# A change to a kernel

A Trainium2 kernel in Tile. Each change is traced through the code before it is run; then its result is given, and at the end why.

## The inputs

From the reference program:

~~~python
D_MODEL = 1024
BATCH = 1
SEQ = 1024
DEPTH = 1
D_MIX = D_MODEL
GDN_HEADS = 4
GDN_HEAD_DIM = 128
GDN_WIDTH = GDN_HEADS * GDN_HEAD_DIM
POOL_WINDOWS = (2, 4, 8, 16)
POOL_GROUPS = len(POOL_WINDOWS)
POOL_WIDTH = D_MIX - GDN_WIDTH
POOL_GROUP_DIM = POOL_WIDTH // POOL_GROUPS
CONV_K = 4
CHUNK = 64
D_FF = ((8 * D_MODEL // 3 + 255) // 256) * 256
D_IN = 4 * GDN_WIDTH + 2 * GDN_HEADS + POOL_WIDTH
N_MOD = 9
EPS = 1e-6
kernel_name = "hybrid_gdn_pool_macaron_adaln"
_drawn_inputs = setup_inputs
def setup_inputs(seed: int = 0) -> dict:
    key = jax.random.key(seed)
    ks = jax.random.split(key, 24)
    f32 = jnp.float32
    L, D = DEPTH, D_MODEL
    def nrm(k, shape, scale):
        return jax.random.normal(k, shape, f32) * scale
    def gain(k, shape):
        return 1.0 + 0.02 * jax.random.normal(k, shape, f32)
    dt = jnp.exp(jax.random.uniform(ks[11], (L, GDN_HEADS), f32, np.log(1e-3), np.log(1e-1)))
    return {
        "x": nrm(ks[0], (BATCH, SEQ, D), 1.0),
        "c": nrm(ks[1], (BATCH, D), 1.0),
        "w_ada": nrm(ks[2], (L, D, N_MOD * D), 0.5 * D ** -0.5),
        "b_ada": nrm(ks[3], (L, N_MOD * D), 0.01),
        "norm_ffn1": gain(ks[4], (L, D)),
        "ffn1_gate": nrm(ks[5], (L, D, D_FF), D ** -0.5),
        "ffn1_up": nrm(ks[6], (L, D, D_FF), D ** -0.5),
        "ffn1_down": nrm(ks[7], (L, D_FF, D), D_FF ** -0.5),
        "norm_mix": gain(ks[8], (L, D)),
        "w_in": nrm(ks[9], (L, D, D_IN), D ** -0.5),
        "conv_w": nrm(ks[10], (L, CONV_K, 3 * GDN_WIDTH), CONV_K ** -0.5),
        "a_log": jnp.log(jax.random.uniform(ks[12], (L, GDN_HEADS), f32, 1.0, 16.0)),
        "dt_bias": dt + jnp.log(-jnp.expm1(-dt)),
        "gdn_norm": gain(ks[13], (L, GDN_HEAD_DIM)),
        "pool_w": nrm(ks[14], (L, POOL_GROUPS, POOL_GROUP_DIM, POOL_GROUP_DIM), POOL_GROUP_DIM ** -0.5),
        "pool_scale": gain(ks[15], (L, POOL_WIDTH)),
        "w_out": nrm(ks[16], (L, D_MIX, D), D_MIX ** -0.5),
        "norm_ffn2": gain(ks[17], (L, D)),
        "ffn2_gate": nrm(ks[18], (L, D, D_FF), D ** -0.5),
        "ffn2_up": nrm(ks[19], (L, D, D_FF), D ** -0.5),
        "ffn2_down": nrm(ks[20], (L, D_FF, D), D_FF ** -0.5),
        "final_norm": gain(ks[21], (D,)),
    }
def setup_inputs(seed=0):
    import zlib
    import numpy as np
    out = dict(_drawn_inputs(seed))
    spreads = {}
    factors = {'b_ada': 5.518,
     'norm_ffn1': 8.0,
     'norm_mix': 8.0,
     'a_log': 2.745,
     'gdn_norm': 38.744,
     'pool_scale': 28.714,
     'norm_ffn2': 40.699,
     'final_norm': 7.84}
    for name, (base, spread) in spreads.items():
        noise = np.random.default_rng([zlib.crc32(name.encode()), seed]).standard_normal(out[name].shape)
        drawn = base * np.exp(spread * noise) if base else spread * noise
        out[name] = __import__('jax').numpy.asarray(drawn.astype(out[name].dtype))
    for name, factor in factors.items():
        out[name] = (out[name] * factor).astype(out[name].dtype)
    return out
~~~

## The kernel

This version passes the check below.

~~~python
from contextlib import ExitStack
import concourse.bass as bass
import concourse.tile as tile
from concourse import mybir
from concourse._compat import with_exitstack
from concourse.masks import make_identity
F32 = mybir.dt.float32
F32R = mybir.dt.float32r
AF = mybir.ActivationFunctionType
ALU = mybir.AluOpType
AX = mybir.AxisListType
P = 128
D = 1024
T = 1024
HT = 512
KT = D // P
DFF = 2816
NH = 4
NBH = 4
EPS = 1e-6
GROUPS = [(0, 4), (4, 4), (8, 4), (12, 4), (16, 3), (19, 3)]
WINDOWS = (2, 4, 8, 16)
@with_exitstack
def hybrid_layer_kernel(
    ctx: ExitStack,
    tc: tile.TileContext,
    x, c, w_ada, b_ada, norm_ffn1, ffn1_gate, ffn1_up, ffn1_down, norm_mix, w_in, conv_w,
    a_log, dt_bias, gdn_norm, pool_w, pool_scale, w_out, norm_ffn2, ffn2_gate, ffn2_up,
    ffn2_down, final_norm, out,
):
    nc = tc.nc
    V, S, G, PE = nc.vector, nc.scalar, nc.gpsimd, nc.tensor
    uid = [0]
    def nm(s):
        uid[0] += 1
        return f"{s}_{uid[0]}"
    const = ctx.enter_context(tc.tile_pool(name="const", bufs=1))
    apool = ctx.enter_context(tc.tile_pool(name="apool", bufs=1))
    hpool = ctx.enter_context(tc.tile_pool(name="hpool", bufs=1))
    gpool = ctx.enter_context(tc.tile_pool(name="gpool", bufs=1))
    rawp = ctx.enter_context(tc.tile_pool(name="rawp", bufs=4))
    splitp = ctx.enter_context(tc.tile_pool(name="splitp", bufs=6))
    work = ctx.enter_context(tc.tile_pool(name="work", bufs=2))
    small = ctx.enter_context(tc.tile_pool(name="small", bufs=4))
    psum = ctx.enter_context(tc.tile_pool(name="psum", bufs=2, space=bass.MemoryType.PSUM))
    dram = ctx.enter_context(tc.tile_pool(name="dram", bufs=1, space=bass.MemoryType.DRAM))
    def bank(tag="mm"):
        bufs = {"mm": 2, "aux": 3, "rec": 1, "po": 2}[tag]
        return psum.tile([P, HT], F32, tag=tag, bufs=bufs, name=nm(tag))
    def pm():
        return work.tile([P, HT], F32, tag="pm", bufs=4, name=nm("pm"))
    def cvt(n=HT):
        return work.tile([P, n], F32, tag="cv", bufs=4, padded_shape=[P, 528], name=nm("cv"))
    def gtile(i, dt=F32):
        return gpool.tile([P, HT], dt, tag=f"G{i}", name=nm(f"G{i}"))
    def atile(i):
        return apool.tile([P, HT], F32, tag=f"A{i}", name=nm(f"A{i}"))
    def htile(k, h):
        return hpool.tile([P, 2, HT], F32R, tag=f"H{k}_{h}", name=nm(f"H{k}_{h}"))
    def cst(shape, name):
        return const.tile(shape, F32, tag=name, name=name)
    ident = cst([P, P], "ident")
    make_identity(nc, ident)
    ones = cst([P, P], "ones")
    G.memset(ones, 1.0)
    mgt = cst([P, P], "mgt")
    G.affine_select(out=mgt, in_=ones, pattern=[[-1, P]], compare_op=ALU.is_gt, fill=0.0, base=0, channel_multiplier=1)
    mle = cst([P, P], "mle")
    G.affine_select(out=mle, in_=ones, pattern=[[1, P]], compare_op=ALU.is_ge, fill=0.0, base=0, channel_multiplier=-1)
    LEVELS = [16, 32, 64]
    lmask = cst([P, 3, P], "lmask")
    V.memset(lmask, 0.0)
    for i, s in enumerate(LEVELS):
        nb = P // (2 * s)
        v = lmask[:, i].rearrange("p (b two s) -> p b two s", two=2, s=s)[:, :, 0, :]
        o = ones.rearrange("p (b two s) -> p b two s", two=2, s=s)[:, :, 0, :]
        G.affine_select(out=v, in_=o, pattern=[[-2 * s, nb], [0, s]], compare_op=ALU.is_ge, fill=0.0, base=-s, channel_multiplier=1)
        G.affine_select(out=v, in_=v, pattern=[[2 * s, nb], [0, s]], compare_op=ALU.is_ge, fill=0.0, base=2 * s - 1, channel_multiplier=-1)
    ratio = cst([P, 4, 16], "ratio")
    V.memset(ratio, 1.0)
    for g, w in enumerate(WINDOWS):
        for t in range(w - 1):
            V.memset(ratio[:, g, t : t + 1], float(w) / (t + 1))
    epsc = cst([P, 1], "epsc")
    V.memset(epsc, EPS)
    neghalf = cst([P, 8], "neghalf")
    V.memset(neghalf, -0.5)
    crow = gtile(0)[0:8, 0:P]
    nc.sync.dma_start(out=crow, in_=c.rearrange("a (k p) -> (a k) p", p=P))
    xs = {}
    xv = x.rearrange("a (n p) d -> p (a n) d", p=P)
    A = {}
    def load_x(h):
        for n in range(4):
            if h == 0:
                t = hpool.tile([P, D], F32, tag=f"H{n}_1", name=nm("x"))
                nc.sync.dma_start(out=t, in_=xv[:, n])
                xs[h, n] = (t[:, 0:HT], t[:, HT:D])
            else:
                t = (gtile(8 + 2 * n), gtile(9 + 2 * n))
                for b in range(2):
                    nc.sync.dma_start(out=t[b], in_=xv[:, 4 + n, b * HT : (b + 1) * HT])
                xs[h, n] = t
    load_x(0)
    rows = gtile(2)[:, 0:P]
    rows2 = gtile(3)[0:48, 0:P]
    for lo, hi, v in ((0, 72, b_ada), (72, 80, norm_ffn1), (80, 88, norm_mix), (88, 96, norm_ffn2), (96, 100, pool_scale)):
        nc.gpsimd.dma_start(out=rows[lo:hi], in_=v.rearrange("a (k p) -> (a k) p", p=P))
    nc.gpsimd.dma_start(out=rows[100:101], in_=gdn_norm)
    nc.gpsimd.dma_start(out=rows2, in_=conv_w.rearrange("a j (k p) -> (a j k) p", p=P))
    cols = cst([P, 101], "cols")
    ccols = cst([P, 48], "ccols")
    cs = cst([P, 8], "cs")
    ps = bank("po")
    PE.transpose(ps[:, 0:8], crow, ident[0:8, 0:8])
    S.activation(cs, ps[:, 0:8], AF.Silu)
    ps = bank("po")
    PE.transpose(ps[:, 0:101], rows[0:101, :], ident[0:101, 0:101])
    PE.transpose(ps[:, 128:176], rows2, ident[0:48, 0:48])
    V.tensor_copy(cols, ps[:, 0:101])
    V.tensor_copy(ccols, ps[:, 128:176])
    def transpose_x(h):
        ss = small.tile([P, 2, 4], F32, tag="xss", bufs=2, name=nm("xss"))
        for n in range(4):
            for b in range(2):
                junk = cvt()
                if h == 0:
                    V.tensor_tensor_reduce(out=junk, in0=xs[h, n][b], in1=xs[h, n][b], scale=1.0, scalar=0.0, op0=ALU.mult, op1=ALU.add, accum_out=ss[:, b, n : n + 1])
                else:
                    S.activation(junk, xs[h, n][b], AF.Square, accum_out=ss[:, b, n : n + 1])
        rx = small.tile([P, 4], F32, tag="rx", bufs=2, name=nm("rx"))
        V.tensor_tensor(rx, ss[:, 0], ss[:, 1], op=ALU.add)
        S.activation(rx, rx, AF.Sqrt, bias=epsc, scale=1.0 / D)
        V.reciprocal(rx, rx)
        diag = cvt()
        for n in range(4):
            V.tensor_scalar(diag[:, n * P : (n + 1) * P], ident, rx[:, n : n + 1], None, op0=ALU.mult)
        for d in range(KT):
            ps = bank("aux")
            for n in range(4):
                PE.transpose(ps[:, n * P : (n + 1) * P], xs[h, n][d // 4][:, (d % 4) * P : (d % 4 + 1) * P], ident)
            A[d, h] = atile(d + 8 * h)
            S.copy(A[d, h], ps)
        ps = bank("aux")
        PE.matmul(ps, lhsT=ones, rhs=diag, start=True, stop=True)
        R = work.tile([P, HT], F32, tag="U", bufs=4, name=nm("R"))
        S.copy(R, ps)
        return R
    mod = [cst([P, 8], f"mod{j}") for j in range(9)]
    acol = [cst([P, 8], f"acol{i}") for i in range(3)]
    wav = w_ada.rearrange("a (k p) m -> p (a k) m", p=P)
    def ada_quarter(q):
        acc = work.tile([P, 2, 256], F32, tag="U", bufs=4, name=nm("ada"))
        tiles = []
        for i in range(4):
            t = hpool.tile([P, 2, 2, 256], F32, tag=f"H{4 + i}_{q % 2}", name=nm("adah"))
            for k in range(2):
                nc.sync.dma_start(out=t[:, k], in_=w_ada.rearrange("a (k p) (j m) -> p (a k) j m", p=P, m=D)[:, 2 * i + k, 0:2, q * 256 : (q + 1) * 256])
            tiles.append(t)
        for k in range(KT):
            raw = tiles[k // 2][:, k % 2]
            if k == 0:
                V.tensor_scalar(acc, raw, cs[:, 0:1], None, op0=ALU.mult)
            else:
                V.scalar_tensor_tensor(acc, raw, cs[:, k : k + 1], acc, op0=ALU.mult, op1=ALU.add)
        ps = bank("aux")
        for j in range(2):
            for i in range(2):
                PE.transpose(ps[:, (2 * j + i) * P : (2 * j + i + 1) * P], acc[:, j, i * P : (i + 1) * P], ident)
        red = small.tile([P, 4], F32, tag="red", name=nm("red"))
        V.tensor_reduce(red, ps.rearrange("p (m k) -> p m k", k=P), axis=AX.X, op=ALU.add)
        for j in range(2):
            sl = slice(q * 2, q * 2 + 2)
            V.tensor_tensor(mod[j][:, sl], red[:, 2 * j : 2 * j + 2], cols[:, j * 8 + q * 2 : j * 8 + q * 2 + 2], op=ALU.add)
        V.scalar_tensor_tensor(acol[0][:, sl], mod[1][:, sl], 1.0, cols[:, 72 + q * 2 : 74 + q * 2], op0=ALU.add, op1=ALU.mult)
    def ada_chunk(j, ch):
        m0 = j * D + ch * 512
        acc = work.tile([P, HT], F32, tag="U", bufs=4, name=nm("ada"))
        for k in range(KT):
            raw = rawp.tile([P, HT], F32, tag="raw", name=nm("adaw"))
            nc.sync.dma_start(out=raw, in_=wav[:, k, m0 : m0 + 512])
            if k == 0:
                V.tensor_scalar(acc, raw, cs[:, 0:1], None, op0=ALU.mult)
            else:
                V.scalar_tensor_tensor(acc, raw, cs[:, k : k + 1], acc, op0=ALU.mult, op1=ALU.add)
        ps = bank("aux")
        for i in range(4):
            PE.transpose(ps[:, i * P : (i + 1) * P], acc[:, i * P : (i + 1) * P], ident)
        red = small.tile([P, 4], F32, tag="red", name=nm("red"))
        V.tensor_reduce(red, ps.rearrange("p (m k) -> p m k", k=P), axis=AX.X, op=ALU.add)
        V.tensor_tensor(mod[j][:, ch * 4 : ch * 4 + 4], red, cols[:, j * 8 + ch * 4 : j * 8 + ch * 4 + 4], op=ALU.add)
    fg = [cst([P, 8], f"fg{i}") for i in range(2)]
    def make_acol(i, ch):
        sl = slice(ch * 4, ch * 4 + 4)
        V.scalar_tensor_tensor(acol[i][:, sl], mod[3 * i + 1][:, sl], 1.0, cols[:, 72 + 8 * i + ch * 4 : 76 + 8 * i + ch * 4], op0=ALU.add, op1=ALU.mult)
    def wunit(src):
        n = src.shape[1]
        raw = rawp.tile([P, 4, P], F32, tag="raw", name=nm("raw"))
        nc.sync.dma_start(out=raw[:, :n], in_=src)
        ws = splitp.tile([P, 2, 4, P], F32R, tag="split", name=nm("split"))
        S.copy(ws[:, 0, :n], raw[:, :n])
        V.tensor_tensor(ws[:, 1, :n], raw[:, :n], ws[:, 0, :n].bitcast(F32), op=ALU.subtract)
        return ws
    def wcol(w, j, off=0):
        v = w.rearrange("a (k p) f -> p (a k) f", p=P)
        return [wunit(v[:, 4 * u : 4 * u + 4, off + j * P : off + (j + 1) * P]) for u in range(2)]
    def mm3(ps, ws, j, mv, first, last):
        PE.matmul(ps, lhsT=ws[:, 0, j], rhs=mv[0], start=first, stop=False)
        PE.matmul(ps, lhsT=ws[:, 0, j], rhs=mv[1], start=False, stop=False)
        PE.matmul(ps, lhsT=ws[:, 1, j], rhs=mv[0], start=False, stop=last)
    def hi_lo(dst, src):
        S.copy(dst[0], src)
        V.tensor_tensor(dst[1], src, dst[0].bitcast(F32), op=ALU.subtract)
    H = {}
    def norm_scale(acc):
        ps = bank("aux")
        PE.matmul(ps, lhsT=ones, rhs=acc, start=True, stop=True)
        R = work.tile([P, HT], F32, tag="U", bufs=4, name=nm("R"))
        S.activation(R, ps, AF.Sqrt, bias=epsc, scale=1.0 / D)
        V.reciprocal(R, R)
        return R
    def modulate(h, R, i, src, ks=range(KT)):
        for k in ks:
            xn = pm()
            a, b = acol[i][:, k : k + 1], mod[3 * i][:, k : k + 1]
            V.scalar_tensor_tensor(xn, src[k, h], a, R, op0=ALU.mult, op1=ALU.mult)
            ht = htile(k, h)
            H[k, h] = ht
            S.activation(ht[:, 0], xn, AF.Identity, bias=b)
            V.scalar_tensor_tensor(ht[:, 1], xn, b, ht[:, 0].bitcast(F32), op0=ALU.add, op1=ALU.subtract)
    def sq_add(acc, src, first):
        if first:
            S.activation(acc, src, AF.Square)
        else:
            sq = cvt()
            S.activation(sq, src, AF.Square)
            G.tensor_tensor(acc, acc, sq, op=ALU.add)
    def new_acc():
        return work.tile([P, HT], F32, tag="U", bufs=4, name=nm("acc"))
    def proj(ps, units, h):
        for k in range(KT):
            mm3(ps, units[k // 4], k % 4, (H[k, h][:, 0], H[k, h][:, 1]), k == 0, k == KT - 1)
    def ffn(wg, wu, wd, gate, hooks, after_half, kt_outer=False):
        wdv = wd.rearrange("a (f p) d -> p (a f) d", p=P)
        def silu(ps):
            s = cvt()
            S.activation(s, ps, AF.Silu)
            return s
        def glu(i, h, ps, s):
            g32 = pm()
            V.tensor_tensor(g32, ps, s, op=ALU.mult)
            gts[i, h] = (gtile(4 * i + 2 * h, F32R), gtile(4 * i + 2 * h + 1, F32R))
            hi_lo(gts[i, h], g32)
        for gi, (f0, nf) in enumerate(GROUPS):
            gts = {}
            i0 = 0
            if gi == 0 and kt_outer:
                for f in range(2):
                    for h in range(2):
                        glu(f, h, pss[f, 1, h], silu(pss[f, 0, h]))
                i0 = 2
            elif gi == 0:
                ug, uu, ug1 = wcol(wg, f0), wcol(wu, f0), wcol(wg, f0 + 1)
                s = {}
                for h in range(2):
                    for i, u in ((0, ug), (None, uu), (1, ug1)):
                        ps = bank()
                        proj(ps, u, h)
                        if i is None:
                            glu(0, h, ps, s[0, h])
                        else:
                            s[i, h] = silu(ps)
                uu1 = wcol(wu, f0 + 1)
                for h in range(2):
                    ps = bank()
                    proj(ps, uu1, h)
                    glu(1, h, ps, s[1, h])
                i0 = 2
            for i in range(i0, nf):
                for hk in hooks.get(f0 + i, ()):
                    hk()
                ug, uu = wcol(wg, f0 + i), wcol(wu, f0 + i)
                s = []
                for h in range(2):
                    ps = bank()
                    proj(ps, ug, h)
                    s.append(silu(ps))
                for h in range(2):
                    ps = bank()
                    proj(ps, uu, h)
                    glu(i, h, ps, s[h])
            last = gi == len(GROUPS) - 1
            def down(u, d, h):
                ps = bank()
                for i in range(nf):
                    mm3(ps, u, i, gts[i, h], i == 0, i == nf - 1)
                V.scalar_tensor_tensor(A[d, h], ps, gate[:, d : d + 1], A[d, h], op0=ALU.mult, op1=ALU.add)
            if not last:
                for d in range(KT):
                    u = wunit(wdv[:, f0 : f0 + nf, d * P : (d + 1) * P])
                    for h in range(2):
                        down(u, d, h)
            else:
                for h in range(2):
                    st = after_half[0](h)
                    for d in range(KT):
                        u = wunit(wdv[:, f0 : f0 + nf, d * P : (d + 1) * P])
                        down(u, d, h)
                        after_half[1](h, d, st)
                    after_half[2](h, st)
    def make_fg(i, j):
        V.tensor_scalar(fg[i], mod[j], 0.5, None, op0=ALU.mult)
    def w0_units(u):
        return [[wunit(w.rearrange("a (k p) f -> p (a k) f", p=P)[:, 4 * u : 4 * u + 4, f * P : (f + 1) * P]) for w in (ffn1_gate, ffn1_up)] for f in range(2)]
    def first_mm(h, ks):
        for k in ks:
            for f in range(2):
                for m in range(2):
                    mm3(pss[f, m, h], w0[f][m], k % 4, (H[k, h][:, 0], H[k, h][:, 1]), k == 0, k == KT - 1)
    pss = {(f, m, 0): bank("po" if f else "mm") for f in range(2) for m in range(2)}
    R0 = transpose_x(0)
    ada_quarter(0)
    w0 = w0_units(0)
    modulate(0, R0, 0, A, range(0, 2))
    first_mm(0, range(0, 2))
    ada_quarter(1)
    modulate(0, R0, 0, A, range(2, 4))
    load_x(1)
    first_mm(0, range(2, 4))
    R1 = transpose_x(1)
    modulate(1, R1, 0, A, range(0, 4))
    ada_quarter(2)
    ada_quarter(3)
    for f in range(2):
        for m in range(2):
            pss[f, m, 1] = bank("rec" if f + m == 2 else "aux")
    first_mm(1, range(0, 4))
    w0 = w0_units(1)
    modulate(0, R0, 0, A, range(4, 8))
    first_mm(0, range(4, 8))
    modulate(1, R1, 0, A, range(4, 8))
    first_mm(1, range(4, 8))
    hooks1 = {}
    seq = [(j, ch) for j in (2, 4, 3, 5, 7, 6, 8) for ch in range(2)]
    for i, (j, ch) in enumerate(seq):
        hooks1[2 + i] = [lambda j=j, ch=ch: ada_chunk(j, ch)]
    hooks1[3].append(lambda: make_fg(0, 2))
    hooks1[8] += [lambda: make_acol(1, 0), lambda: make_acol(1, 1)]
    hooks1[14] += [lambda: make_acol(2, 0), lambda: make_acol(2, 1)]
    hooks1[15].append(lambda: make_fg(1, 8))
    park = {}
    def mid1(h, d, acc):
        sq_add(acc, A[d, h], d == 0)
        park[d, h] = dram.tile([P, HT], F32, tag=f"park{d}_{h}", name=nm("park"))
        G.dma_start(out=park[d, h], in_=A[d, h])
    def end1(i):
        def f(h, acc):
            modulate(h, norm_scale(acc), i, A)
        return f
    ffn(
        ffn1_gate, ffn1_up, ffn1_down, fg[0],
        hooks1,
        (lambda h: new_acc(), mid1, end1(1)), kt_outer=True,
    )
    wba = cst([P, KT, 8], "wba")
    nc.sync.dma_start(out=wba, in_=w_in.rearrange("a (k p) f -> p (a k) f", p=P)[:, :, 2048:2056])
    wbs = const.tile([P, KT, 16], F32R, tag="wbs", name="wbs")
    S.copy(wbs[:, :, 0:8], wba)
    V.tensor_tensor(wbs[:, :, 8:16], wba, wbs[:, :, 0:8].bitcast(F32), op=ALU.subtract)
    dtb = cst([P, 4], "dtb")
    nc.sync.dma_start(out=dtb, in_=dt_bias.partition_broadcast(P).rearrange("p a h -> p (a h)"))
    alg = cst([P, 4], "alg")
    nc.sync.dma_start(out=alg, in_=a_log.partition_broadcast(P).rearrange("p a h -> p (a h)"))
    pw = cst([P, 4, P], "pw")
    nc.sync.dma_start(out=pw, in_=pool_w.rearrange("a g i o -> i (a g) o"))
    bas = {}
    def proj_ba(h):
        ps = bank()
        for k in range(KT):
            PE.matmul(ps[0:16], lhsT=wbs[:, k], rhs=H[k, h][:, 0], start=(k == 0), stop=False)
            PE.matmul(ps[0:16], lhsT=wbs[:, k], rhs=H[k, h][:, 1], start=False, stop=(k == KT - 1))
        bas[h] = gtile(14 + h)
        S.copy(bas[h][0:16], ps[0:16])
    beta = cst([P, NH, 8], "beta")
    gg = cst([P, NH, 8], "gg")
    ex = cst([P, 3, NH, 8], "ex")
    def gates():
        ps = bank("aux")
        for n in range(8):
            PE.transpose(ps[:, n * 16 : n * 16 + 16], bas[n // 4][0:16, (n % 4) * P : (n % 4 + 1) * P], ident[0:16, 0:16])
        gt = pm()
        off = [192]
        sb = gt[:, 0:128].rearrange("p (n j) -> p n j", j=16)
        V.tensor_copy(sb, ps[:, 0:128].rearrange("p (n j) -> p n j", j=16))
        bt = gt[:, 128:192].rearrange("p (n j) -> p n j", j=8)
        V.tensor_tensor(bt, sb[:, :, 0:8], sb[:, :, 8:16], op=ALU.add)
        bv = bt[:, :, 0:4].rearrange("p n h -> p h n")
        av = bt[:, :, 4:8].rearrange("p n h -> p h n")
        def t32():
            off[0] += 32
            return gt[:, off[0] - 32 : off[0]].rearrange("p (h n) -> p h n", n=8)
        e = t32()
        S.activation(beta, bv, AF.Sigmoid)
        xx = t32()
        V.tensor_tensor(xx, av, dtb.unsqueeze(2).broadcast_to([P, NH, 8]), op=ALU.add)
        ax = t32()
        V.scalar_tensor_tensor(ax, xx, -1.0, xx, op0=ALU.mult, op1=ALU.max)
        nea = gt[:, 400:404]
        S.activation(e, ax, AF.Exp, scale=-1.0)
        S.activation(nea, alg, AF.Exp)
        s1, s2, pl = t32(), t32(), t32()
        V.tensor_scalar(s2, e, 2.0, None, op0=ALU.add)
        V.reciprocal(s2, s2)
        V.tensor_tensor(s1, e, s2, op=ALU.mult)
        V.tensor_tensor(s2, s1, s1, op=ALU.mult)
        V.tensor_scalar(pl, s2, 2.0 / 17, None, op0=ALU.mult)
        for kk in (15, 13, 11, 9, 7, 5, 3):
            V.scalar_tensor_tensor(pl, pl, 2.0 / kk, s2, op0=ALU.add, op1=ALU.mult)
        V.scalar_tensor_tensor(pl, pl, 2.0, s1, op0=ALU.add, op1=ALU.mult)
        V.tensor_scalar(xx, xx, 0.0, None, op0=ALU.max)
        V.tensor_tensor(xx, xx, pl, op=ALU.add)
        V.tensor_scalar(nea, nea, -1.0, None, op0=ALU.mult)
        V.tensor_tensor(gg, xx, nea.unsqueeze(2).broadcast_to([P, NH, 8]), op=ALU.mult)
        ps = bank("aux")
        gv = gg.rearrange("p h n -> p (h n)")
        for i, m in enumerate((mle, mgt, ones)):
            PE.matmul(ps[:, i * 32 : i * 32 + 32], lhsT=m, rhs=gv, start=True, stop=True)
        S.activation(ex.rearrange("p i h n -> p (i h n)"), ps[:, 0:96], AF.Exp)
    qk = {}
    carry = cst([P, 12, 3], "carry")
    pcarry = cst([P, 4, 16], "pcarry")
    def conv_tile(ps, ct, h, dst):
        cv = cvt(528)
        if h == 0:
            V.memset(cv[:, 13:16], 0.0)
            S.copy(carry[:, ct], ps[:, 509:512])
        else:
            S.copy(cv[:, 13:16], carry[:, ct])
        S.copy(cv[:, 16:528], ps)
        acc = cvt()
        V.tensor_scalar(acc, cv[:, 16:528], ccols[:, 36 + ct : 37 + ct], None, op0=ALU.mult)
        for j in range(3):
            V.scalar_tensor_tensor(acc, cv[:, 13 + j : 525 + j], ccols[:, j * 12 + ct : j * 12 + ct + 1], acc, op0=ALU.mult, op1=ALU.add)
        S.activation(dst, acc, AF.Silu)
    def qkv_dst(hd, which, h):
        if which < 2:
            t = atile(4 * (hd % 3) + 2 * which + h)
        else:
            t = gtile(12 + h)
        qk[hd, which, h] = t
        return t
    def proj_qkv(hd, first=False):
        order = [0, 1, 2]
        if first:
            us = [wcol(w_in, 4 * w + hd) for w in order]
            for h in range(2):
                for w in order:
                    ps = bank()
                    proj(ps, us[w], h)
                    conv_tile(ps, 4 * w + hd, h, qkv_dst(hd, w, h))
                proj_ba(h)
        else:
            for w in order:
                u = wcol(w_in, 4 * w + hd)
                for h in range(2):
                    ps = bank()
                    proj(ps, u, h)
                    conv_tile(ps, 4 * w + hd, h, qkv_dst(hd, w, h))
    zs = {}
    def proj_z(hd):
        u = wcol(w_in, 12 + hd)
        for h in range(2):
            ps = bank()
            proj(ps, u, h)
            zs[hd, h] = work.tile([P, HT], F32, tag="zs", bufs=4, name=nm("zs"))
            S.activation(zs[hd, h], ps, AF.Silu)
    mix = {}
    b4 = [P, NBH, P]
    def v4(t):
        return t.rearrange("p (n j) -> p n j", n=NBH)
    def bc_cols(cl):
        return cl.unsqueeze(2).broadcast_to(b4)
    def bc_mask(m):
        return m.unsqueeze(1).broadcast_to(b4)
    def blk(t, n):
        return t[:, n * P : (n + 1) * P]
    def sm(shape, tag, bufs=3):
        return work.tile(shape, F32, tag=tag, bufs=bufs, name=nm(tag))
    def full(t):
        return t.rearrange("(n x) -> n x", x=16512)[:, 0:16384].rearrange("n (p c) -> p n c", c=P)
    def diag_blocks(t):
        return t.rearrange("(m y) -> m y", y=2064)[:, 0:2048].rearrange("m (r c) -> m r c", c=P)[:, :, 0:16]
    ones16 = ones[0:64, 0:16].unsqueeze(1).broadcast_to([64, 16, 16])
    XD = {}
    zt = cvt()
    V.memset(zt, 0.0)
    for par in range(2):
        for h in range(2):
            XD[par, h] = dram.tile([4 * 16512], F32, tag=f"xd{par}{h}", name=f"xd{par}{h}")
            G.dma_start(out=full(XD[par, h]), in_=v4(zt))
    def gdn_base(hd, sts):
        ub, xb, tb = (pm()[0:64, 0:256].rearrange("p (r c) -> p r c", c=16) for _ in range(3))
        for h in range(2):
            ud = dram.tile([4 * 16512], F32, tag=f"ud{h}", bufs=2, name=nm("ud"))
            nc.sync.dma_start(out=full(ud), in_=v4(sts[h]["U"]))
            dv = diag_blocks(ud)
            nc.sync.dma_start(out=ub[32 * h : 32 * h + 32], in_=dv)
        G.affine_select(out=xb, in_=ones16, pattern=[[1, 16], [-1, 16]], compare_op=ALU.is_equal, fill=0.0, base=0, channel_multiplier=0)
        for j in range(15, 0, -1):
            shp = [64, j, 16 - j]
            t = tb[:, 0:j, j:16]
            V.tensor_tensor(t, ub[:, 0:j, j : j + 1].broadcast_to(shp), xb[:, j : j + 1, j:16].broadcast_to(shp), op=ALU.mult)
            V.tensor_tensor(xb[:, 0:j, j:16], xb[:, 0:j, j:16], t, op=ALU.subtract)
        for h in range(2):
            dv = diag_blocks(XD[hd % 2, h])
            nc.sync.dma_start(out=dv, in_=xb[32 * h : 32 * h + 32])
            X = gset(hd, 2, h)
            nc.sync.dma_start(out=v4(X), in_=full(XD[hd % 2, h]))
            sts[h]["X"] = X
    def gdn_levels(hd, h, st):
        U, X = st["U"], st["X"]
        for i in range(4, 7):
            XT = pm()
            if i < 6:
                V.transpose(XT, X)
            else:
                ps = bank("aux")
                for n in range(4):
                    PE.transpose(blk(ps, n), blk(X, n), ident)
                S.copy(XT, ps)
            ps = bank("aux")
            for n in range(4):
                PE.matmul(blk(ps, n), lhsT=blk(U, n), rhs=blk(XT, n), start=True, stop=True)
            W = pm()
            V.tensor_tensor(v4(W), v4(ps), bc_mask(lmask[:, i - 4]), op=ALU.mult)
            psx = bank("aux")
            for n in range(4):
                PE.matmul(blk(psx, n), lhsT=blk(W, n), rhs=blk(X, n), start=True, stop=True)
            V.tensor_tensor(X, X, psx, op=ALU.subtract)
    def gdn_pre(hd, h):
        q, k, v = (qk[hd, w, h] for w in range(3))
        ns = slice(4 * h, 4 * h + 4)
        st = {}
        rhs = pm()
        G.tensor_tensor(v4(rhs), bc_mask(mle), bc_cols(gg[:, hd, ns]), op=ALU.mult)
        ps = bank("aux")
        PE.matmul(ps, lhsT=mgt, rhs=rhs, start=True, stop=True)
        dec = pm()
        S.activation(dec, ps, AF.Exp)
        G.affine_select(out=v4(dec), in_=v4(dec), pattern=[[0, NBH], [1, P]], compare_op=ALU.is_ge, fill=0.0, base=0, channel_multiplier=-1)
        ss = sm([P, 8], "ss", 4)
        junk = sm([P, P], "junk", 1)
        ktok = gset(hd, 0, h)
        ps = bank("aux")
        for n in range(4):
            PE.transpose(blk(ps, n), blk(k, n), ident)
        S.copy(ktok, ps)
        for n in range(4):
            S.activation(junk, blk(ktok, n), AF.Square, accum_out=ss[:, n : n + 1])
        ps = bank("aux")
        for n in range(4):
            PE.transpose(blk(ps, n), blk(q, n), ident)
        for n in range(4):
            S.activation(junk, blk(ps, n), AF.Square, accum_out=ss[:, 4 + n : 5 + n])
        V.tensor_scalar(ss, ss, EPS, None, op0=ALU.add)
        r = sm([P, 8], "r", 4)
        G.tensor_tensor(r, ss, neghalf, op=ALU.pow)
        sq = sm([P, 4], "sq", 4)
        V.tensor_tensor(sq, ss[:, 0:4], r[:, 0:4], op=ALU.mult)
        w = sm([P, 4], "w", 4)
        V.tensor_tensor(w, r[:, 0:4], r[:, 0:4], op=ALU.mult)
        V.tensor_tensor(w, w, beta[:, hd, ns], op=ALU.mult)
        nw = sm([P, 4], "nw", 4)
        V.tensor_scalar(nw, w, -1.0, None, op0=ALU.mult)
        nwe = sm([P, 4], "nwe", 4)
        V.tensor_tensor(nwe, nw, ex[:, 1, hd, ns], op=ALU.mult)
        rq2 = sm([P, 4], "rq2", 4)
        rq = sm([P, 4], "rq", 4)
        V.tensor_scalar(rq, r[:, 4:8], P ** -0.5, None, op0=ALU.mult)
        V.tensor_tensor(rq2, rq, rq, op=ALU.mult)
        vp = gset(hd, 1, h)
        ps = bank("aux")
        for n in range(4):
            PE.transpose(blk(ps, n), blk(v, n), ident)
        V.tensor_tensor(v4(vp), v4(ps), bc_cols(sq), op=ALU.mult)
        psk = bank("aux")
        for n in range(4):
            PE.matmul(blk(psk, n), lhsT=blk(k, n), rhs=blk(k, n), start=True, stop=True)
        dw = pm()
        V.tensor_tensor(v4(dw), v4(dec), bc_cols(w), op=ALU.mult)
        U = sm([P, HT], "U", 4)
        V.tensor_tensor(U, psk, dw, op=ALU.mult)
        psq = bank("aux")
        for n in range(4):
            PE.matmul(blk(psq, n), lhsT=blk(k, n), rhs=blk(q, n), start=True, stop=True)
        pt = gset(hd, 3, h)
        V.tensor_tensor(pt, psq, dec, op=ALU.mult)
        st.update(q=q, k=k, ktok=ktok, vp=vp, pt=pt, U=U, nw=nw, nwe=nwe, rq=rq, rq2=rq2)
        return st
    def gset(hd, i, h):
        j = 2 * i + h
        if hd % 2 == 0:
            return atile(12 + j) if j < 4 else gtile(j - 4)
        return gtile(4 + j)
    state = {}
    def gdn_rec(hd, h, st):
        if h == 0:
            s0 = sm([P, P], "S", 2)
            V.memset(s0, 0.0)
            state[hd] = s0
        po1, po2 = bank("po"), bank("po")
        ns = slice(4 * h, 4 * h + 4)
        for n in range(4):
            g = 4 * h + n
            s0 = state[hd]
            ps = bank("rec")
            PE.matmul(blk(ps, 0), lhsT=blk(st["k"], n), rhs=s0, start=True, stop=True)
            R = sm([P, P], "Rr", 2)
            V.scalar_tensor_tensor(R, blk(ps, 0), ex[:, 0, hd, g : g + 1], blk(st["vp"], n), op0=ALU.mult, op1=ALU.subtract)
            PE.matmul(blk(po1, n), lhsT=blk(st["q"], n), rhs=s0, start=True, stop=True)
            PE.matmul(blk(ps, 1), lhsT=blk(st["X"], n), rhs=R, start=True, stop=True)
            v3 = sm([P, P], "v3", 2)
            V.tensor_scalar(v3, blk(ps, 1), st["nwe"][:, n : n + 1], None, op0=ALU.mult)
            v2 = sm([P, P], "v2", 2)
            S.mul(v2, blk(ps, 1), st["nw"][:, n : n + 1])
            PE.matmul(blk(ps, 2), lhsT=blk(st["ktok"], n), rhs=v3, start=True, stop=True)
            s1 = sm([P, P], "S", 2)
            V.scalar_tensor_tensor(s1, s0, ex[:, 2, hd, g : g + 1], blk(ps, 2), op0=ALU.mult, op1=ALU.add)
            PE.matmul(blk(po2, n), lhsT=blk(st["pt"], n), rhs=v2, start=True, stop=True)
            state[hd] = s1
        o = st["vp"]
        V.tensor_tensor(v4(o), v4(po1), bc_cols(ex[:, 0, hd, ns]), op=ALU.mult)
        V.tensor_tensor(o, o, po2, op=ALU.add)
        oss = sm([P, 4], "oss", 2)
        junk = sm([P, P], "junk", 1)
        for n in range(4):
            S.activation(junk, blk(o, n), AF.Square, accum_out=oss[:, n : n + 1])
        sc = sm([P, 4], "sc", 2)
        V.scalar_tensor_tensor(sc, oss, 1.0 / P, st["rq2"], op0=ALU.mult, op1=ALU.mult)
        V.tensor_scalar(sc, sc, EPS, None, op0=ALU.add)
        G.tensor_tensor(sc, sc, neghalf[:, 0:4], op=ALU.pow)
        V.tensor_tensor(sc, sc, st["rq"], op=ALU.mult)
        V.tensor_tensor(v4(o), v4(o), bc_cols(sc), op=ALU.mult)
        ps = po1
        for n in range(4):
            PE.transpose(blk(ps, n), blk(o, n), ident)
        mix[hd, h] = gtile(14 + h) if hd == 0 else atile(2 + 2 * hd + h)
        V.scalar_tensor_tensor(mix[hd, h], ps, cols[:, 100:101], zs[hd, h], op0=ALU.mult, op1=ALU.mult)
    def gdn_head(hd):
        sts = [gdn_pre(hd, h) for h in range(2)]
        gdn_base(hd, sts)
        return sts
    def gdn_tail(hd, sts):
        for h in range(2):
            gdn_levels(hd, h, sts[h])
        proj_z(hd)
        for h in range(2):
            gdn_rec(hd, h, sts[h])
    def pool_groups():
        pend = []
        def finish():
            g, h, po = pend.pop()
            ps = bank()
            PE.matmul(ps, lhsT=pw[:, g], rhs=po, start=True, stop=True)
            mix[4 + g, h] = gtile(h) if g == 3 else atile(10 + 2 * g + h)
            S.mul(mix[4 + g, h], ps, cols[:, 96 + g : 97 + g])
        for g in range(4):
            w = WINDOWS[g]
            u = wcol(w_in, 16 + g, 8)
            for h in range(2):
                ps = bank()
                proj(ps, u, h)
                p = cvt(528)
                if h == 0:
                    V.memset(p[:, 0:16], 0.0)
                    S.copy(pcarry[:, g], ps[:, 496:512])
                else:
                    S.copy(p[:, 0:16], pcarry[:, g])
                S.copy(p[:, 16:528], ps)
                if pend:
                    finish()
                ab = [cvt(528), cvt(528)]
                cur, sh, lo = p, 1, 0
                for lev in range(g + 1):
                    nxt = ab[lev % 2]
                    lo += sh
                    G.tensor_tensor(nxt[:, lo:528], cur[:, lo:528], cur[:, lo - sh : 528 - sh], op=ALU.add)
                    cur = nxt
                    sh *= 2
                if h == 0:
                    V.tensor_tensor(cur[:, 16:32], cur[:, 16:32], ratio[:, g], op=ALU.mult)
                po = ab[(g + 1) % 2][:, 16:528]
                V.scalar_tensor_tensor(po, cur[:, 16:528], 1.0 / w, p[:, 16:528], op0=ALU.mult, op1=ALU.subtract)
                pend.append((g, h, po))
        finish()
    proj_qkv(0, first=True)
    gates()
    gs = {0: gdn_head(0)}
    proj_qkv(1)
    for hd in range(NH):
        if hd + 1 < NH:
            gs[hd + 1] = gdn_head(hd + 1)
        gdn_tail(hd, gs[hd])
        if hd + 2 < NH:
            proj_qkv(hd + 2)
    pool_groups()
    mixs = {}
    def mix_split(k, h):
        t = htile(k, h)
        hi_lo((t[:, 0], t[:, 1]), mix[k, h])
        mixs[k, h] = (t[:, 0], t[:, 1])
    for h in range(2):
        for k in (4, 5, 6, 7, 0, 1, 2):
            mix_split(k, h)
    acc = new_acc()
    tmp = {}
    wov = w_out.rearrange("a (k p) f -> p (a k) f", p=P)
    for d in range(KT):
        tmp[d] = gtile((2, 3, 12, 13, 0, 1, 14, 15)[d])
        G.dma_start(out=tmp[d], in_=park[d, 0])
    for d in range(KT):
        u = wcol(w_out, d)
        ps = bank()
        order = [4, 5, 6, 7, 0, 1, 2]
        for i, k in enumerate(order):
            mm3(ps, u[k // 4], k % 4, mixs[k, 0], i == 0, i == len(order) - 1)
        V.scalar_tensor_tensor(tmp[d], ps, mod[5][:, d : d + 1], tmp[d], op0=ALU.mult, op1=ALU.add)
    mix_split(3, 0)
    for d in range(KT):
        u = wunit(wov[:, 3:4, d * P : (d + 1) * P])
        ps = bank()
        mm3(ps, u, 0, mixs[3, 0], True, True)
        A[d, 0] = atile((4, 5, 6, 7, 12, 13, 14, 15)[d])
        V.scalar_tensor_tensor(A[d, 0], ps, mod[5][:, d : d + 1], tmp[d], op0=ALU.mult, op1=ALU.add)
        sq_add(acc, A[d, 0], d == 0)
    mix_split(3, 1)
    modulate(0, norm_scale(acc), 2, A)
    acc = new_acc()
    for d in range(KT):
        A[d, 1] = atile((0, 1, 2, 3, 10, 11, 8, 9)[d])
        G.dma_start(out=A[d, 1], in_=park[d, 1])
    for d in range(KT):
        u = wcol(w_out, d)
        ps = bank()
        for k in range(KT):
            mm3(ps, u[k // 4], k % 4, mixs[k, 1], k == 0, k == KT - 1)
        V.scalar_tensor_tensor(A[d, 1], ps, mod[5][:, d : d + 1], A[d, 1], op0=ALU.mult, op1=ALU.add)
        sq_add(acc, A[d, 1], d == 0)
    modulate(1, norm_scale(acc), 2, A)
    fn = []
    for b in range(2):
        fn.append(work.tile([P, HT], F32, tag="zs", bufs=4, name=nm("fn")))
        nc.sync.dma_start(out=fn[b], in_=final_norm[b * HT : (b + 1) * HT].partition_broadcast(P))
    outv = out.rearrange("a (n p) d -> p (a n) d", p=P)
    def final(h, st):
        for n in range(4):
            pss = [bank("po"), bank("po")]
            ssq = sm([P, 2], "fss", 2)
            junk = cvt()
            for b in range(2):
                for i in range(4):
                    PE.transpose(blk(pss[b], i), blk(A[4 * b + i, h], n), ident)
                S.activation(junk, pss[b], AF.Square, accum_out=ssq[:, b : b + 1])
            r = sm([P, 1], "fr", 2)
            V.tensor_tensor(r, ssq[:, 0:1], ssq[:, 1:2], op=ALU.add)
            S.activation(r, r, AF.Sqrt, bias=epsc, scale=1.0 / D)
            V.reciprocal(r, r)
            for b in range(2):
                o = pm()
                V.scalar_tensor_tensor(o, pss[b], r, fn[b], op0=ALU.mult, op1=ALU.mult)
                G.dma_start(out=outv[:, 4 * h + n, b * HT : (b + 1) * HT], in_=o)
    ffn(ffn2_gate, ffn2_up, ffn2_down, fg[1], {}, (lambda h: None, lambda h, d, st: None, final))
_INS = ['x', 'c', 'w_ada', 'b_ada', 'norm_ffn1', 'ffn1_gate', 'ffn1_up', 'ffn1_down', 'norm_mix', 'w_in', 'conv_w',
        'a_log', 'dt_bias', 'gdn_norm', 'pool_w', 'pool_scale', 'w_out', 'norm_ffn2', 'ffn2_gate', 'ffn2_up',
        'ffn2_down', 'final_norm']
def kernel(**inputs):
    import numpy as _np
    import concourse.bacc as _bacc
    from concourse.bass_utils import run_bass_kernel_spmd as _run
    nc = _bacc.Bacc("TRN2", target_bir_lowering=False, num_devices=1)
    arrays, args = {}, []
    for name in _INS:
        a = _np.ascontiguousarray(inputs[name])
        arrays[f"in_{name}"] = a
        args.append(nc.dram_tensor(f"in_{name}", a.shape, mybir.dt.from_np(a.dtype), kind="ExternalInput").ap())
    args.append(nc.dram_tensor("out_0", (1, T, D), F32, kind="ExternalOutput").ap())
    with tile.TileContext(nc) as tc:
        hybrid_layer_kernel(tc, *args)
    r = _run(nc, [arrays], core_ids=[0])
    return r.results[0]["out_0"]
~~~

## The check

Each version is built for the chip and then run in the instruction-level simulator with its race detector on. The run must end, and the outputs must be finite and agree with the reference within bounds. A version can fail by a data race, a semaphore race, a deadlock, NaN or inf, wrong values, a read of memory that it has not written, or a refusal by the build. The simulator fills memory that was never written with NaN and refuses most reads of bytes that still belong to an earlier tile. Tile gives a tile its slot at its first write; tiles of one tag take their slots in the order in which the code first writes them, while other ready work may be reordered; a deadlock over slots is found when the kernel is built.

## Change 1, to the kernel above

~~~diff
--- before.py
+++ after.py
@@ -29,7 +29,17 @@
     ffn2_down, final_norm, out,
 ):
     nc = tc.nc
-    V, S, G, PE = nc.vector, nc.scalar, nc.gpsimd, nc.tensor
+    pinned = set()
+    class Pin:
+        def __init__(self, engine, key):
+            self.engine, self.key = engine, key
+        def __getattr__(self, name):
+            f = getattr(self.engine, name)
+            def g(*args, **kwargs):
+                ins = f(*args, **kwargs)
+                return tc.keep_in_program_order(ins) if self.key in pinned else ins
+            return g
+    V, S, G, PE = Pin(nc.vector, "V"), Pin(nc.scalar, "S"), nc.gpsimd, Pin(nc.tensor, "PE")
     uid = [0]
     def nm(s):
         uid[0] += 1
@@ -153,7 +163,7 @@
         acc = work.tile([P, 2, 256], F32, tag="U", bufs=4, name=nm("ada"))
         tiles = []
         for i in range(4):
-            t = hpool.tile([P, 2, 2, 256], F32, tag=f"H{4 + i}_{q % 2}", name=nm("adah"))
+            t = hpool.tile([P, 2, 2, 256], F32, tag=f"H{4 + i}_{q // 3}", name=nm("adah"))
             for k in range(2):
                 nc.sync.dma_start(out=t[:, k], in_=w_ada.rearrange("a (k p) (j m) -> p (a k) j m", p=P, m=D)[:, 2 * i + k, 0:2, q * 256 : (q + 1) * 256])
             tiles.append(t)
@@ -220,6 +230,10 @@
         V.reciprocal(R, R)
         return R
     def modulate(h, R, i, src, ks=range(KT)):
+        pend = []
+        def low():
+            xn, b, ht = pend.pop(0)
+            V.scalar_tensor_tensor(ht[:, 1], xn, b, ht[:, 0].bitcast(F32), op0=ALU.add, op1=ALU.subtract)
         for k in ks:
             xn = pm()
             a, b = acol[i][:, k : k + 1], mod[3 * i][:, k : k + 1]
@@ -227,7 +241,11 @@
             ht = htile(k, h)
             H[k, h] = ht
             S.activation(ht[:, 0], xn, AF.Identity, bias=b)
-            V.scalar_tensor_tensor(ht[:, 1], xn, b, ht[:, 0].bitcast(F32), op0=ALU.add, op1=ALU.subtract)
+            pend.append((xn, b, ht))
+            if len(pend) > 2:
+                low()
+        while pend:
+            low()
     def sq_add(acc, src, first):
         if first:
             S.activation(acc, src, AF.Square)
@@ -255,9 +273,15 @@
             gts = {}
             i0 = 0
             if gi == 0 and kt_outer:
-                for f in range(2):
-                    for h in range(2):
-                        glu(f, h, pss[f, 1, h], silu(pss[f, 0, h]))
+                s1 = []
+                for h in range(2):
+                    glu(0, h, pss[0, 1, h], silu(pss[0, 0, h]))
+                    s1.append(silu(pss[1, 0, h]))
+                uu1 = wcol(wu, f0 + 1)
+                for h in range(2):
+                    ps = bank()
+                    proj(ps, uu1, h)
+                    glu(1, h, ps, s1[h])
                 i0 = 2
             elif gi == 0:
                 ug, uu, ug1 = wcol(wg, f0), wcol(wu, f0), wcol(wg, f0 + 1)
@@ -310,14 +334,15 @@
                     after_half[2](h, st)
     def make_fg(i, j):
         V.tensor_scalar(fg[i], mod[j], 0.5, None, op0=ALU.mult)
+    first = ((0, 0, ffn1_gate), (0, 1, ffn1_up), (1, 0, ffn1_gate))
     def w0_units(u):
-        return [[wunit(w.rearrange("a (k p) f -> p (a k) f", p=P)[:, 4 * u : 4 * u + 4, f * P : (f + 1) * P]) for w in (ffn1_gate, ffn1_up)] for f in range(2)]
+        return {(f, m): wunit(w.rearrange("a (k p) f -> p (a k) f", p=P)[:, 4 * u : 4 * u + 4, f * P : (f + 1) * P]) for f, m, w in first}
     def first_mm(h, ks):
         for k in ks:
-            for f in range(2):
-                for m in range(2):
-                    mm3(pss[f, m, h], w0[f][m], k % 4, (H[k, h][:, 0], H[k, h][:, 1]), k == 0, k == KT - 1)
-    pss = {(f, m, 0): bank("po" if f else "mm") for f in range(2) for m in range(2)}
+            for f, m, _ in first:
+                mm3(pss[f, m, h], w0[f, m], k % 4, (H[k, h][:, 0], H[k, h][:, 1]), k == 0, k == KT - 1)
+    pinned.add("V")
+    pss = {(0, 0, 0): bank("mm"), (0, 1, 0): bank("mm"), (1, 0, 0): bank("po"), (0, 0, 1): bank("po"), (0, 1, 1): bank("rec")}
     R0 = transpose_x(0)
     ada_quarter(0)
     w0 = w0_units(0)
@@ -328,18 +353,18 @@
     load_x(1)
     first_mm(0, range(2, 4))
     R1 = transpose_x(1)
+    pss[1, 0, 1] = bank("aux")
     modulate(1, R1, 0, A, range(0, 4))
     ada_quarter(2)
+    first_mm(1, range(0, 4))
+    modulate(0, R0, 0, A, range(4, 6))
     ada_quarter(3)
-    for f in range(2):
-        for m in range(2):
-            pss[f, m, 1] = bank("rec" if f + m == 2 else "aux")
-    first_mm(1, range(0, 4))
+    modulate(0, R0, 0, A, range(6, 8))
     w0 = w0_units(1)
-    modulate(0, R0, 0, A, range(4, 8))
     first_mm(0, range(4, 8))
     modulate(1, R1, 0, A, range(4, 8))
     first_mm(1, range(4, 8))
+    pinned.clear()
     hooks1 = {}
     seq = [(j, ch) for j in (2, 4, 3, 5, 7, 6, 8) for ch in range(2)]
     for i, (j, ch) in enumerate(seq):
~~~

### Trace

1. The hunks, in order.
 - `Pin` wraps `nc.vector`, `nc.scalar` and `nc.tensor`. A call goes through `tc.keep_in_program_order` while its key is in `pinned`.
 - `ada_quarter` changes its hpool tag from `H{4+i}_{q % 2}` to `H{4+i}_{q // 3}`.
 - `modulate` defers the low-half write by up to two trips (tags `pm`, `H{k}_{h}`).
 - The `kt_outer` branch of `ffn` uses three early accumulators per half and recomputes the second up column through `uu1` (tags `cv`, `mm`, `split`, `raw`).
 - `w0_units` and `first_mm` iterate over `first`, with dict keys `(f, m)`.
 - `pss` is spread as two `mm`, two `po`, one `rec` and one `aux`.
 - The prologue moves `first_mm(1, range(0, 4))` and splits `modulate(0, R0, 0, A, range(4, 8))` around `ada_quarter(3)`. `pinned.clear()` follows.

2. `Pin`. `__getattr__` fires only for names other than `engine` and `key`, which are instance attributes, so there is no recursion. With `pinned` empty, `g` returns `ins` unchanged. Only "V" is ever added, so S and PE stay as before. `make_identity(nc, ident)` takes `nc`, not the wrapper. No call site uses a V return value. The body of `keep_in_program_order` is not printed; by its name it orders the pinned vector instructions as traced. Can that order deadlock? It cannot if running every instruction in program order never needs a slot whose holder is read later. Slots of one tag go out in code order, so the earliest unscheduled instruction would then always be able to run. The next steps count live tiles in program order.

3. Tag `H4_0` (and `H5_0` to `H7_0`), one slot each. First writers in code order are quarter 0, quarter 1, quarter 2, then `htile(4, 0)`. Quarter 0's last readers are the V multiply-adds over `tiles[k // 2][:, k % 2]`, all traced before quarter 1's DMA; likewise for 1 and 2. The call `modulate(0, R0, 0, A, range(4, 6))` comes after `ada_quarter(2)`, whose loop has read all four tiles. Quarter 3 has `q // 3 = 1`, so it takes `H4_1` to `H7_1`, not yet used: `load_x(0)` took `H0_1` to `H3_1`. `modulate(1, R1, 0, A, range(4, 8))` takes `H4_1` to `H7_1` after quarter 3's reads. Each tile is 2·2·256·4 = 4096 bytes, equal to `[P, 2, HT]`. Serial order holds.

4. Are the modulation columns written before they are read? Quarter q writes columns 2q and 2q+1 of `mod[0]`, `mod[1]` and `acol[0]`. `range(0, 2)` follows quarter 0; `range(2, 4)` and half 1's `range(0, 4)` follow quarter 1. `range(4, 6)` follows quarter 2, which wrote columns 4 and 5. `range(6, 8)` follows quarter 3, which wrote 6 and 7. Half 1's `range(4, 8)` is later still. No column is read early.

5. The deferral in `modulate`, eight trips. Trips 0 and 1 leave `pend` at 1 and 2. Trip 2 allocates a third `pm`, reaches length 3, and `low` pops trip 0. Trip 3 again starts with two live and makes three. After trip 7 two remain and the `while` drains them. Three live is within `bufs=4`. For two trips `range(4, 6)` both drain at the end. The popped tuple carries its own `xn`, `b` and `ht`, so `xn` from trip k pairs with column k. `ht[:, 0]` is written by `S.activation` before the popped read. `mm3` reads `H[k, h][:, 1]` only after the function returns, so both halves are written. The later callers run the same counts unpinned; `R` stays live for the whole function in tag `U`.

6. Tag `U`, four slots. R0 lives from `transpose_x(0)` to `range(6, 8)`, R1 to the last `modulate`, and an `ada` accumulator comes and goes: at most three. Tag `cv` in `transpose_x`: junk tiles end at their own write, and `diag` ends at its matmul. `red` has four slots and is read inside its quarter. `xss` and `rx` have two each for two calls. The pinned serial order therefore never overflows these.

7. PSUM. The total stays 2+3+1+2 = 8 banks. The two early `po` tiles are read by `S.activation(cs, ...)` and the copies into `cols` and `ccols` before `first_mm`. Then `po` holds `(1,0,0)` and `(0,0,1)`, `mm` holds `(0,0,0)` and `(0,1,0)`, and `rec` holds `(0,1,1)`. `pss[1, 0, 1] = bank("aux")` is created before quarter 2 but first written in `first_mm(1, range(0, 4))`, after quarter 2's transposes. It pins one of three `aux` slots; quarter 3 and later `ada_chunk` calls use the other two, one at a time.

8. Does a `first_mm` start flag clear another open group? The Trainium skill's PSUM page says such a flag clears its whole bank over the quadrants written. Each of the six groups has its own `[P, HT]` tile of 512·4 = 2048 bytes, a whole bank, so transposes and other groups cannot touch it. Start is at k=0 and stop at k=7. For half 0 the calls give k 0,1 then 2,3 then 4..7; for half 1, 0..3 then 4..7. Each k appears once.

9. `w0` and tag `split`, six slots. `w0_units(0)` makes three, `w0_units(1)` three more. The first three are last read in `first_mm(1, range(0, 4))`, before `w0_units(1)`. The lookup `w0[f, m]` matches keys `(0,0)`, `(0,1)`, `(1,0)`, and `k % 4` with u=1 for k 4..7 selects the right rows. `uu1` then adds two tiles; the slots of the first trio are free. The outer name `first` is shadowed by parameters in `mm3`, `sq_add` and `proj_qkv`, so those keep their meaning.

10. The `ffn` branch. h=0: `glu(0, 0, pss[0,1,0], silu(pss[0,0,0]))`, then `s1[0]` from `pss[1,0,0]`; h=1 likewise from `po`, `rec`, `aux`. Live `cv`: at most two of four in program order, `s1[0]` with the current silu, then `s1[0]` with `s1[1]`. Both `mm` banks have been read when `proj(ps, uu1, 0)` wants one. `wcol(wu, f0 + 1)` is up column 1, over all eight k with all sixteen `H` tiles written, so `glu(1, h, ps, s1[h])` equals the removed `pss[1, 1, h]` product. `gts[0, h]` take G0 to G3 and `gts[1, h]` G4 to G7; x half 1 sits in G8 to G15. `(1, 1)` is not referenced anywhere else; `final` has a local `pss`.

11. Added operands: the moved vector operations are the same instructions on the same SBUF or PSUM operands, with at most one PSUM input in `V.tensor_tensor(g32, ps, s)`. Nothing new reaches GpSimd or a DMA.

12. Weighing: no place above leads to a fault. The riskiest new access is `htile(4, 0)` taking the slot that three ada quarters share under a pinned vector order; the position of `range(4, 6)` after `ada_quarter(2)`, whose reads are all traced first, closes it. The remaining doubt is the unprinted `keep_in_program_order`. The forecast is a pass.

Verdict before the run: it passes the check (chance of passing: 88 in 100).

### Result

The version passed the check.

## Why change 1 passed

A near version deadlocked:

~~~text
DeadlockException: Deadlock detected!
Tile adaw_177_844 (needed by I-845, InstDMACopy from kernel.py::191) is waiting for a slot of tag 'raw' of pool 'rawp' (bufs=4); all of that tag's slots are held by raw_144_675, raw_146_680, raw_148_685, raw_150_690.
Tile aux_138_655 (needed by I-656, InstMatmult from kernel.py::39) is waiting for a slot of tag 'aux' of pool 'psum' (bufs=3); all of that tag's slots are held by aux_125_572, aux_126_573, aux_127_574.
If the tiles on a line above must be live at the same time, raise bufs= for their tag or give some of them another tag.
  line 800, in kernel: with tile.TileContext(nc) as tc:
~~~

From that version to this one (the hunks that bear on the fault; 2 others are left out):

~~~diff
--- before.py
+++ after.py
@@ -266,7 +274,13 @@
             i0 = 0
             if gi == 0 and kt_outer:
-                for f in range(2):
-                    for h in range(2):
-                        glu(f, h, pss[f, 1, h], silu(pss[f, 0, h]))
+                s1 = []
+                for h in range(2):
+                    glu(0, h, pss[0, 1, h], silu(pss[0, 0, h]))
+                    s1.append(silu(pss[1, 0, h]))
+                uu1 = wcol(wu, f0 + 1)
+                for h in range(2):
+                    ps = bank()
+                    proj(ps, uu1, h)
+                    glu(1, h, ps, s1[h])
                 i0 = 2
             elif gi == 0:
@@ -321,13 +335,13 @@
     def make_fg(i, j):
         V.tensor_scalar(fg[i], mod[j], 0.5, None, op0=ALU.mult)
+    first = ((0, 0, ffn1_gate), (0, 1, ffn1_up), (1, 0, ffn1_gate))
     def w0_units(u):
-        return [[wunit(w.rearrange("a (k p) f -> p (a k) f", p=P)[:, 4 * u : 4 * u + 4, f * P : (f + 1) * P]) for w in (ffn1_gate, ffn1_up)] for f in range(2)]
+        return {(f, m): wunit(w.rearrange("a (k p) f -> p (a k) f", p=P)[:, 4 * u : 4 * u + 4, f * P : (f + 1) * P]) for f, m, w in first}
     def first_mm(h, ks):
         for k in ks:
-            for f in range(2):
-                for m in range(2):
-                    mm3(pss[f, m, h], w0[f][m], k % 4, (H[k, h][:, 0], H[k, h][:, 1]), k == 0, k == KT - 1)
+            for f, m, _ in first:
+                mm3(pss[f, m, h], w0[f, m], k % 4, (H[k, h][:, 0], H[k, h][:, 1]), k == 0, k == KT - 1)
     pinned.add("V")
-    pss = {(f, m, 0): bank("po" if f else "mm") for f in range(2) for m in range(2)}
+    pss = {(0, 0, 0): bank("mm"), (0, 1, 0): bank("mm"), (1, 0, 0): bank("po"), (0, 0, 1): bank("po"), (0, 1, 1): bank("rec")}
     R0 = transpose_x(0)
     ada_quarter(0)
@@ -340,9 +354,7 @@
     first_mm(0, range(2, 4))
     R1 = transpose_x(1)
+    pss[1, 0, 1] = bank("aux")
     modulate(1, R1, 0, A, range(0, 4))
     ada_quarter(2)
-    for f in range(2):
-        for m in range(2):
-            pss[f, m, 1] = bank("rec" if f + m == 2 else "aux")
     first_mm(1, range(0, 4))
     modulate(0, R0, 0, A, range(4, 6))
~~~

The place that could break is tag `aux` (three banks) while half 1's accumulators are open across `ada_quarter(3)`. That quarter needs an `aux` bank for its transposes. The accumulators close only in `first_mm(1, range(4, 8))`, whose columns 6 and 7 quarter 3 must first supply. So at least one `aux` bank must stay free.

Here `pss` spreads half 1 over `po`, `rec` and one `aux` (`pss[1, 0, 1] = bank("aux")`), which leaves two. Dropping the fourth accumulator, with `uu1` recomputed in `ffn`, makes that placement fit.

The near version gave three of half 1's four accumulators `aux`: `bank("rec" if f + m == 2 else "aux")`. The message lists `aux_125`, `aux_126`, `aux_127` as holders and `aux_138` waiting. Counting `nm` calls from 128 (`rec`) through four tiles of `range(4, 6)`, `ada` and four `adah` gives 138, the bank of quarter 3. The `raw` line is likely a consequence: the pinned V subtractions that read `raw_144` to `raw_150` stand behind quarter 3's reduction.

The kernel before the change traced quarters 2 and 3 before it first wrote those accumulators. The message names the holders; that a slot is held until its tile's last reader is inferred from the code.

On a chip. No chip run of this version is shown, and a pass in the simulator leaves that open.

The trace in hindsight. No step that bears on the result is false. One clause of step 7 is too narrow, without harm: the first `ada_chunk` is traced after `silu(pss[1, 0, 1])` has read the `aux` accumulator, so in program order those calls have all three banks. Step 7 decided it: one accumulator in `aux`, which leaves the other two to quarter 3. Step 12 ranked `htile(4, 0)` as the riskiest access, but the near run broke over the `aux` banks instead; the `H` slot order is sound as step 3 counted it. Steps 2 and 12 rest on the unprinted `keep_in_program_order`. The pass settles that this pinned order builds and gives right values; the near run shows the order can deadlock when program order itself needs a fourth `aux` bank. That the old `aux` spread would deadlock without pinning is not run, though the cycle through quarter 3's columns does not need it.

To carry over. When a matmul accumulation is moved to start before a step that feeds its own later operands, count the PSUM banks of that step's tag with the open accumulators held, and check that one remains free.
